# A change to a kernel

A Trainium2 kernel in Tile. Each change is traced through the code before it is run; then its result is given, and at the end why.

## The inputs

From the reference program:

~~~python
D_MODEL = 1024
BATCH = 1
SEQ = 256
DEPTH = 1
MOBA_HEADS = 8
MOBA_HEAD_DIM = 64
MOBA_BLOCK = 256
MOBA_TOPK = 3
MOBA_Q_CHUNK = 64
DIFF_HEADS = 4
DIFF_HEAD_DIM = 64
ATTN_Q_BLOCK = 128
ROPE_THETA = 10000.0
N_GROUPS = 4
EXPERTS_PER_GROUP = 8
N_EXPERTS = N_GROUPS * EXPERTS_PER_GROUP
EXPERT_TOPK = 2
D_EXPERT = 512
NORM_EPS = 1e-6
NEG_INF = -1e30
MOBA_WIDTH = MOBA_HEADS * MOBA_HEAD_DIM
DIFF_QK_WIDTH = DIFF_HEADS * 2 * DIFF_HEAD_DIM
DIFF_V_WIDTH = DIFF_HEADS * 2 * DIFF_HEAD_DIM
_SEGMENTS = (MOBA_WIDTH, MOBA_WIDTH, MOBA_WIDTH, DIFF_QK_WIDTH, DIFF_QK_WIDTH, DIFF_V_WIDTH, D_MODEL, D_MODEL)
IN_WIDTH = sum(_SEGMENTS)
IN_SPLITS = tuple(int(s) for s in np.cumsum(_SEGMENTS)[:-1])
kernel_name = 'hybrid_moba_diffattn_hmoe_adaln'
_drawn_inputs = setup_inputs
def setup_inputs(seed: int = 0) -> dict:
    key = jax.random.key(seed)
    ks = jax.random.split(key, 24)
    D = D_MODEL
    def nrm(k, shape, scale):
        return jax.random.normal(k, shape, jnp.float32) * scale
    return {
        'x': nrm(ks[0], (BATCH, SEQ, D), 1.0),
        'c': nrm(ks[1], (BATCH, D), 1.0),
        'w_ada': nrm(ks[2], (DEPTH, D, 6 * D), 0.5 * D ** -0.5),
        'b_ada': nrm(ks[3], (DEPTH, 6 * D), 0.02),
        'norm1_g': 1.0 + nrm(ks[4], (DEPTH, D), 0.02),
        'w_in': nrm(ks[5], (DEPTH, D, IN_WIDTH), D ** -0.5),
        'lambda_q1': nrm(ks[6], (DEPTH, DIFF_HEAD_DIM), 0.1),
        'lambda_k1': nrm(ks[7], (DEPTH, DIFF_HEAD_DIM), 0.1),
        'lambda_q2': nrm(ks[8], (DEPTH, DIFF_HEAD_DIM), 0.1),
        'lambda_k2': nrm(ks[9], (DEPTH, DIFF_HEAD_DIM), 0.1),
        'diff_subln_g': 1.0 + nrm(ks[10], (DEPTH, 2 * DIFF_HEAD_DIM), 0.02),
        'w_proj_moba': nrm(ks[11], (DEPTH, MOBA_WIDTH, D), MOBA_WIDTH ** -0.5),
        'w_proj_diff': nrm(ks[12], (DEPTH, DIFF_V_WIDTH, D), DIFF_V_WIDTH ** -0.5),
        'w_out': nrm(ks[13], (DEPTH, D, D), D ** -0.5),
        'norm2_g': 1.0 + nrm(ks[14], (DEPTH, D), 0.02),
        'w_group': nrm(ks[15], (DEPTH, D, N_GROUPS), D ** -0.5),
        'b_group': nrm(ks[16], (DEPTH, N_GROUPS), 0.01),
        'w_expert': nrm(ks[17], (DEPTH, D, N_EXPERTS), D ** -0.5),
        'b_expert': nrm(ks[18], (DEPTH, N_EXPERTS), 0.01),
        'w_gate': nrm(ks[19], (DEPTH, N_EXPERTS, D, D_EXPERT), D ** -0.5),
        'w_up': nrm(ks[20], (DEPTH, N_EXPERTS, D, D_EXPERT), D ** -0.5),
        'w_down': nrm(ks[21], (DEPTH, N_EXPERTS, D_EXPERT, D), D_EXPERT ** -0.5),
        'final_g': 1.0 + nrm(ks[22], (D,), 0.02),
    }
def setup_inputs(seed=0):
    import zlib
    import numpy as np
    out = dict(_drawn_inputs(seed))
    spreads = {}
    factors = {'b_ada': 2.98,
     'norm1_g': 7.835,
     'lambda_q1': 64.0,
     'lambda_k1': 5.392,
     'lambda_q2': 4.232,
     'lambda_k2': 8.0,
     'diff_subln_g': 8.0,
     'norm2_g': 5.443,
     'b_group': 8.0,
     'b_expert': 8.0,
     'final_g': 8.065}
    for name, (base, spread) in spreads.items():
        noise = np.random.default_rng([zlib.crc32(name.encode()), seed]).standard_normal(out[name].shape)
        drawn = base * np.exp(spread * noise) if base else spread * noise
        out[name] = jnp.asarray(drawn.astype(out[name].dtype))
    for name, factor in factors.items():
        out[name] = (out[name] * factor).astype(out[name].dtype)
    return out
~~~

## The kernel

This version passes the check below. Parts that the changes do not touch are left out, as marked.

~~~python
from contextlib import ExitStack
import numpy as np
import concourse.bass as bass
import concourse.tile as tile
from concourse import mybir
from concourse.bass import ds
from concourse._compat import with_exitstack
F32 = mybir.dt.float32
F32R = mybir.dt.float32r
BF = mybir.dt.bfloat16
I32 = mybir.dt.int32
U32 = mybir.dt.uint32
AF = mybir.ActivationFunctionType
OP = mybir.AluOpType
AX = mybir.AxisListType
PSUM = bass.MemoryType.PSUM
D = 1024
S = 256
KC = 8
NE = 32
FE = 512
EPS = 1e-6
NEG = -1e30
LAM_INIT = 0.8 - 0.6 * 1.0
SMALL = 5
SLOT = 8192
# ... lines 27 to 33 stand in the diff
PLACES = {"x": 25, "xH": 24, "xL": 23, "xn": 22, "xT": 21, "hT": 20, "wsp0": 14,
          "wsp": 20, "qk": 19, "rope": 18, "omf": 17, "g1b0": 17.5, "g1b1": 17.75, "cs": 13, "mask": 13 + 1 / 8,
          "p": 13 + 2 / 8, "v": 12, "part": 12.5, "pt": 26, "vrow": 26 + 1 / 8, "wrow": 26 + 9 / 16, "brow": 26 + 10 / 16,
          "sig0": 13, "sig1": 18, "omh": 26, "part1": 26.5, "mH": 24, "mL": 23, "x2T": 17, "hid": 26, "hq": 26 + 1 / 8,
          "rows": 26 + 2 / 8}
R_N1, R_B, R_N = 0, 8, 56
R_F, R_N2, R_SUB, R_LAM, R_M = 0, 8, 16, 17, 21
def constants():
    inv = (np.float32(1.0) / (np.float32(10000.0) ** (np.arange(0, 64, 2, dtype=np.float32) / np.float32(64)))).astype(np.float32)
    ang = np.arange(S, dtype=np.float32)[:, None] * inv[None, :]
    cos = np.cos(ang).astype(np.float32)
    sin = np.sin(ang).astype(np.float32)
    c = np.concatenate([cos, cos, -sin, sin], axis=1)
    return np.ascontiguousarray(c.reshape(2, 128, 2, 64).transpose(1, 0, 2, 3))
class Arena:
    def __init__(self, nc, size):
        self.nc = nc
        self.base = (nc.sbuf_base + 31) // 32 * 32
        nc.alloc_sbuf_tensor("arena", [128, self.base - nc.sbuf_base + size], mybir.dt.uint8)
        self.free = [(0, size)]
        self.n = 0
    def at(self, off, shape, dt, name):
        self.n += 1
        cols = int(np.prod(shape))
        t = self.nc.alloc_sbuf_tensor_at(f"{name}_{self.n}", [128, cols], dt, offset=self.base + off).ap()
        if len(shape) > 1:
            names = "abcde"[:len(shape)]
            t = t.rearrange(f"p ({' '.join(names)}) -> p {' '.join(names)}", **dict(zip(names[1:], shape[1:])))
        return t
    def get(self, size, high=False):
        best = None
        for i, (o, n) in enumerate(self.free):
# ... lines 66 to 93 left out
def tile_block(ctx: ExitStack, tc: tile.TileContext, d, out):
    nc = tc.nc
    sp, ve, sc, te, gp = nc.sync, nc.vector, nc.scalar, nc.tensor, nc.gpsimd
    ctx.enter_context(tc.manual_schedule(engines={mybir.EngineType.SP}))
    ar = Arena(nc, int(NSLOT * SLOT))
    cp = ctx.enter_context(tc.tile_pool(name="cp", bufs=1))
# ... lines 100 to 103 left out
    def rt(shape, name, dt=F32):
        return cp.tile([128] + shape, dt, name=name, bufs=1)
    def wk(name):
        return psw.tile([128, 512], F32, tag="wk", name=name)
    def v3(ap, k):
        return ap.rearrange("p (k n) -> p k n", k=k)
    def kp(ap):
        return ap.rearrange("(k p) n -> p k n", p=128)
    def pk(ap):
        return ap.rearrange("(p k) n -> p k n", p=128)
    held = {}
    def room(name, size):
        if name not in held:
            held[name] = ar.take(int(PLACES[name] * SLOT), size) if name in PLACES else ar.get(size, True)
            assert held[name] is not None, (name, ar.free)
    def big(name, shape, dt=F32):
        room(name, 4 * int(np.prod(shape)))
        return ar.at(held[name][0], shape, dt, name)
# ... lines 122 to 124 left out
    def drop(name):
        ar.put(held.pop(name))
    def cut(name, size):
        o, n = held[name]
        held[name] = (o, n - size)
        ar.put((o + n - size, size))
    class Turn:
        def __init__(self, name, size, bufs):
            self.name, self.size, self.bufs, self.i = name, size, bufs, 0
            room(name, size * bufs)
        def new(self, shape, dt=F32, name=None):
# ... lines 136 to 142 stand in the diff
            order.extend((kind, n, h) for h in range(2))
    order.extend([("adc", 1, 0), ("adc", 0, 0)])
    for q in range(4):
        order.extend([("winq", 1, q), ("winq", 0, q)])
        if q < 3:
            order.extend([("adc", 1, q + 1), ("adc", 0, q + 1)])
        order.append(("winq", 2, q))
    for w, aa in UNITS:
# ... lines 151 to 155 left out
    for kind, e in [(kind, e) for e in range(NE - 2) for kind in ("gu", "dn")] + \
            [("gu", NE - 2), ("gu", NE - 1), ("dn", NE - 2), ("dn", NE - 1)]:
        order.extend((kind, e, i) for i in range((2 if kind == "gu" else 1) * (2 if e < SMALL else 1) if (kind, e) != ("dn", NE - 1) else len(LAST)))
    got = {}
    extras = []
    state = {"i": 0, "end": None}
    def feed():
        while wanted:
            name, size = wanted[0]
            r = ar.get(size, True)
            if r is None:
                return
            held[name] = r
            wanted.pop(0)
        while state["i"] < len(order) and (state["i"] == 0 or order[state["i"] - 1] != state["end"]):
            u = order[state["i"]]
            kind, n, h = u
            shape = [4, 512]
            if kind == "gu":
                shape = [2, 2, 512] if n < SMALL else [8, 512]
            elif kind == "adc":
                shape = [8, 256]
# ... lines 178 to 184 stand in the diff
            t = ar.at(r[0], shape, F32, kind)
            rows, cols = slice(512 * h, 512 * h + 512), slice(512 * n, 512 * n + 512)
            if kind == "gu":
                for i, name in enumerate(("w_gate", "w_up")):
                    if n < SMALL:
                        sp.dma_start(t[:, i], pk(d[name][0, n])[:, 2 * h:2 * h + 2, :])
                    elif i == h:
                        sp.dma_start(t, pk(d[name][0, n]))
            elif kind == "adc":
                c = D * n + 256 * h
                sp.dma_start(t, kp(d["w_ada"][0, :, c:c + 256]))
            elif kind == "winq":
                sp.dma_start(t, kp(d["w_in"][0, 256 * h:256 * h + 256, cols]))
# ... lines 198 to 205 stand in the diff
            held[u] = r
            got[u] = t
            state["i"] += 1
            if extras and state["i"] > EXTRAS_AT:
                extras.pop(0)()
            if u == state["end"]:
                return
    def upto(u):
        state["end"] = u
        feed()
    def done(u):
        del got[u]
        drop(u)
    crow = cp.tile([KC, 128], F32, name="crow")
    vrow, wrow = big("vrow", [128])[0:R_N], big("wrow", [128])[0:R_M]
    gp.memset(wrow, 0.0)
    def row_load(eng, dst, n):
        eng.dma_start(dst, d[n].rearrange("(k p) -> k p" if n == "final_g" else "o (k p) -> (o k) p", p=128))
    row_load(sc, crow, "c")
    row_load(sc, vrow[R_N1:R_N1 + 8], "norm1_g")
    row_load(sc, vrow[R_B:R_B + 48], "b_ada")
    x_sb = big("x", [2, D])
    xH, xL = big("xH", [KC, S], F32R), big("xL", [KC, S], F32R)
    xn, xT, hT = big("xn", [2, D]), big("xT", [KC, S]), big("hT", [KC, S])
    for t in range(2):
        sp.dma_start(x_sb[:, t, :], d["x"][0, 128 * t:128 * t + 128, :])
    turns = {"wsp": Turn("wsp0", SLOT, 6)}
    cs = big("cs", [2, 2, 64])
    extras.append(lambda: sp.dma_start(cs, d["consts"]))
    extras.append(lambda: row_load(sp, wrow[R_F:R_F + 8], "final_g"))
    extras.append(lambda: row_load(sp, wrow[R_N2:R_N2 + 8], "norm2_g"))
    extras.append(lambda: sp.dma_start(wrow[R_SUB:R_SUB + 1], d["diff_subln_g"]))
    brow = big("brow", [2, 128])
    extras.append(lambda: sp.dma_start(brow[0:128:32], d["b_ada"][:, 2048:3072].rearrange("o (u i n) -> (o i) u n",
                                                                                         u=2, i=4)))
    for i, n in enumerate(("lambda_q1", "lambda_k1", "lambda_q2", "lambda_k2")):
        extras.append(lambda i=i, n=n: sp.dma_start(wrow[R_LAM + i:R_LAM + i + 1, 0:64], d[n]))
# ... lines 243 to 245 left out
    manual.enter_context(tc.manual_schedule(engines={mybir.EngineType.PE, mybir.EngineType.DVE,
                                                     mybir.EngineType.Activation, mybir.EngineType.Pool}))
    io128 = cp.tile([128, 128], F32, name="io128")
    gp.iota(io128, pattern=[[1, 128]], base=0, channel_multiplier=0, allow_small_or_imprecise_dtypes=True)
    pix = cp.tile([128, 1], F32, name="pix")
    gp.iota(pix, pattern=[[1, 1]], base=0, channel_multiplier=1, allow_small_or_imprecise_dtypes=True)
    ones = cp.tile([128, 128], F32, name="ones")
    ve.memset(ones, 1.0)
    nhalf = cp.tile([128, 1], F32, name="nhalf")
    ve.memset(nhalf, -0.5)
    ident = cp.tile([128, 128], F32, name="ident")
    ve.tensor_scalar(ident, io128, pix, None, op0=OP.is_equal)
# ... lines 258 to 261 left out
    gp.memset(oneb, 1.0)
    def warm(n, ps):
        for _ in range(n):
            te.matmul(ps, oneb, oneb[:, None, :].to_broadcast([128, 4, 128]), start=True, stop=True,
                      skip_group_check=True)
    def rstd(ss, n, name, meanwhile=None):
        w = ss.shape[-1]
# ... lines 269 to 271 left out
        ve.tensor_scalar(m, ss, 1.0 / n, EPS, op0=OP.mult, op1=OP.add)
        gp.tensor_tensor(y, m, nhalf.to_broadcast([128, w]), op=OP.pow)
# ... lines 274 to 281 left out
        ve.tensor_tensor(y, y, u, op=OP.mult)
# ... lines 283 to 287 left out
    def columns(rows, n, name):
        p = wk(name)
        te.transpose(p[:, :n], rows, ident[:n, :n])
        return p[:, :n]
    modT = cp.tile([128, 5, KC], F32, name="modT")
    parts = {}
    turns["part"] = Turn("part", 2048, 2)
    def c32(k):
        return ccol[:, k:k + 1].to_broadcast([128, 32])
    def group_sums(blocks, name):
        r = wk(name)
        for i, b in enumerate(blocks):
            te.transpose(r[:, 128 * i:128 * i + 128], b, ident)
        s4 = small.tile([128, 4], F32, tag="s4", name=name + "s")
        ve.tensor_reduce(s4, r.rearrange("p (i g c) -> p i g c", i=4, g=4)[:, :, :, 0], axis=AX.X, op=OP.add)
        return s4
    def ada_first(q, i):
        if i == 0:
            parts["first"] = turns["part"].new([2, 256])
        w = got[("adc", 1 - i, q)]
# ... lines 308 to 311 left out
        def keep():
            sc.activation(parts["first"][:, i, :], p[:, 0:256], AF.Copy)
        return keep
    def ada_first_sum(q):
        part = parts["first"]
        s4 = group_sums([part[:, i, 128 * j:128 * j + 128] for i in range(2) for j in range(2)], f"adq{q}")
        k = slice(2 * q, 2 * q + 2)
        ve.tensor_tensor(modT[:, 0:2, k], v3(s4, 2), ab[:, 0, :, k], op=OP.mult)
        ve.tensor_tensor(modT[:, 0:2, k], modT[:, 0:2, k], ab[:, 1, :, k], op=OP.add)
    def ada_four(u):
        p = wk(f"ada{u}")
        for h in range(2):
            w = got[("ada", u, h)]
# ... lines 325 to 329 left out
        sc.activation(parts[u], p, AF.Copy)
    def ada_sum(u):
        part = parts.pop(u)
        if u in (4, 5):
            q = wk(f"adaq{u}")
            for i in range(4):
                o, cols = slice(32 * i, 32 * i + 1), slice(128 * i, 128 * i + 128)
                ve.scalar_tensor_tensor(part[o, cols], brow[o, u - 4, :], 32.0, part[o, cols], op0=OP.mult, op1=OP.add)
            te.matmul(q, th.to_broadcast([128, 128]), part, start=True, stop=True)
            sc.activation(g1b[u - 4], q, AF.Copy)
            return
        seg, k = u // 2, slice(4 * (u % 2), 4 * (u % 2) + 4)
        s4 = group_sums([part[:, 128 * i:128 * i + 128] for i in range(4)], f"adaq{u}")
        if seg == 4:
            g = R_N2 + k.start
            ve.tensor_tensor(modT[:, 2, k], s4, wec[:, g:g + 4], op=OP.mult)
            ve.tensor_tensor(modT[:, 2, k], modT[:, 2, k], gb1[:, k], op=OP.add)
        else:
            ve.tensor_tensor(modT[:, {3: 3, 5: 4}[seg], k], s4, vec[:, R_B + 4 * u:R_B + 4 * u + 4], op=OP.add)
    def rows_of(q, i, k0, n, width=128):
        for k in range(n):
            te.matmul(q[:, 128 * k:128 * k + 128], modT[:, i, k0 + k:k0 + k + 1].to_broadcast([128, width]), ident,
                      start=True, stop=True, skip_group_check=True)
    ss1 = cp.tile([128, 2], F32, name="ss1")
    gp.tensor_tensor(ss1[:, 0:1], ones[:, 0:1], nhalf, op=OP.pow)
    warm(5, wk("warm0"))
    sc.activation(ccol, columns(crow, KC, "crow"), AF.Silu)
    warm(2, wk("warm1"))
    xt = [[psa.tile([128, 512], F32, tag="acc", name=f"xt{t}{g}") for g in range(2)] for t in range(2)]
    for t in range(2):
        for g in range(2):
            for i in range(4):
                c = 512 * g + 128 * i
                te.transpose(xt[t][g][:, 128 * i:128 * i + 128], x_sb[:, t, c:c + 128], ident)
    ve.scalar_tensor_tensor(xn[:, 0, :], x_sb[:, 0, :], 1.0, x_sb[:, 0, :], op0=OP.mult, op1=OP.mult,
                            accum_out=ss1[:, 0:1])
    sc.activation(xn[:, 1, :], x_sb[:, 1, :], AF.Square, accum_out=ss1[:, 1:2])
# ... lines 367 to 376 left out
    for t in range(2):
        te.matmul(rsp[:, 128 * t:128 * t + 128], rs1[:, t:t + 1].to_broadcast([128, 128]), ident, start=True, stop=True,
                  skip_group_check=True)
# ... lines 380 to 399 left out
    def piece(acc, chunk, lh, ll, k0, last, ts=(0, 1)):
# ... lines 401 to 408 left out
    def half(acc, u, lh, ll, h, last, tail=False):
# ... lines 410 to 422 left out
    def product(units, lh, ll, name, tail=False):
        acc = accs(name)
        for h, u in enumerate(units):
            last = h == len(units) - 1
# ... lines 427 to 492 left out
    def rope(acc, dst, nm, scale=1.0):
# ... lines 494 to 518 left out
    wec = cp.tile([128, R_M], F32, name="wec")
# ... lines 520 to 533 left out
    def softmax(qk, c, nm):
        s = [wk(f"s{nm}{c}{r}") for r in range(2)]
        for t, cols, keys in TQ:
            for r in range(2):
                rows = slice(64 * r, 64 * r + 64)
# ... lines 539 to 541 left out
        for r in range(2):
            p = p_t.new([384])
            m = small.tile([128, 4], F32, tag="sm", bufs=6, name=f"m{nm}{c}{r}")
            for t, cols, keys in TQ:
                ve.tensor_tensor_reduce(p[:, cols], s[r][:, cols], mask[:, 128 - 128 * t:], 1.0, 3e38, op0=OP.add, op1=OP.min,
                                        accum_out=m[:, t:t + 1])
                sc.activation(p[:, cols], p[:, cols], AF.Exp, bias=m[:, t:t + 1], scale=-1.0,
                              accum_out=m[:, 2 + t:3 + t])
# ... lines 550 to 552 left out
    def transpose_p(p, nm):
# ... lines 554 to 556 left out
        pt = pt_t.new([384])
# ... lines 558 to 588 left out
    for h in range(4):
        (p1, m1), (p2, m2) = softmax(qkd, h, "d")
        ve.tensor_scalar(m2[:, 2:4], m2[:, 2:4], nlam, None, op0=OP.mult)
        for t, cols, keys in TQ:
            ve.tensor_scalar(p1[:, cols], p1[:, cols], m1[:, 2 + t:3 + t], None, op0=OP.mult)
            ve.scalar_tensor_tensor(p1[:, cols], p2[:, cols], m2[:, 2 + t:3 + t], p1[:, cols], op0=OP.mult, op1=OP.add)
        pt = transpose_p(p1, f"d{h}")
# ... lines 596 to 601 left out
    sig = [big("sig0", [2, D])]
    feed()
    def gate(u):
        acc = in_proj(u)
        i, n = (u - 6) // 2, (u - 6) % 2
        for t in range(2):
            sc.activation(sig[i][:, t, 512 * n:512 * n + 512], acc[t], AF.Sigmoid)
# ... lines 609 to 611 left out
    for t in range(2):
        for h in range(4):
            vs = slice(128 * h, 128 * h + 128)
            sc.activation(ods[:, t, vs], od[t][:, vs], AF.Square, accum_out=sd[:, 4 * t + h:4 * t + h + 1])
    rsd = rstd(sd, 128, "rsd")
    omd = ar.at(held["qk"][0], [2, 4, S], F32R, "omd")
    for t in range(2):
        for h in range(4):
            vs = slice(128 * h, 128 * h + 128)
            ve.tensor_scalar(ods[:, t, vs], od[t][:, vs], rsd[:, 4 * t + h:4 * t + h + 1], None, op0=OP.mult)
        p = wk(f"odt{t}")
        for h in range(4):
            te.transpose(p[:, 128 * h:128 * h + 128], ods[:, t, 128 * h:128 * h + 128], ident)
        ts = slice(128 * t, 128 * t + 128)
        sc.activation(omd[:, 0, :, ts], v3(p, 4), AF.Copy, scale=gsub)
        ve.scalar_tensor_tensor(omd[:, 1, :, ts], v3(p, 4), gsub, omd[:, 0, :, ts].bitcast(F32),
# ... lines 628 to 630 left out
    sig.append(big("sig1", [2, D]))
    omh = big("omh", [4, S], F32R)
# ... lines 633 to 637 left out
    oml = ar.at(held["omf"][0], [4, S], F32R, "oml")
    sc.activation(omh, omf, AF.Copy)
# ... lines 640 to 643 left out
    mH, mL = big("mH", [KC, S], F32R), big("mL", [KC, S], F32R)
    feed()
    for n in range(2):
        y = [product([(kind, n, 0)], h, l, f"{kind}{n}")
             for kind, h, l in (("wpm", omh, oml), ("wpd", omd[:, 0], omd[:, 1]))]
        cols = slice(512 * n, 512 * n + 512)
        for t in range(2):
            for b in range(2):
                ve.tensor_tensor(sig[b][:, t, cols], sig[b][:, t, cols], y[b][t], op=OP.mult)
            ve.tensor_tensor(sig[0][:, t, cols], sig[0][:, t, cols], sig[1][:, t, cols], op=OP.add)
            p = wk(f"mt{n}{t}")
            for i in range(4):
                te.transpose(p[:, 128 * i:128 * i + 128], sig[0][:, t, 512 * n + 128 * i:512 * n + 128 * i + 128],
                             ident)
            ts = slice(128 * t, 128 * t + 128)
            sc.activation(mH[:, 4 * n:4 * n + 4, ts], v3(p, 4), AF.Copy)
            ve.tensor_sub(mL[:, 4 * n:4 * n + 4, ts], v3(p, 4), mH[:, 4 * n:4 * n + 4, ts].bitcast(F32))
    for n in ("sig0", "sig1", "omf", "omh", "qk"):
        drop(n)
    x2T = big("x2T", [4, S])
    feed()
    ve.tensor_scalar(modT[:, 2, :], modT[:, 2, :], -0.5, None, op0=OP.mult)
    pick = cp.tile([128, KC], F32, name="pick")
    ve.tensor_scalar(pick, io128[:, 0:128:16], pix, -16.0, op0=OP.subtract, op1=OP.is_gt)
    pick0 = rt([KC], "pick0")
    ve.tensor_scalar(pick0, io128[:, 0:128:16], pix, 0.0, op0=OP.subtract, op1=OP.is_le)
    ve.tensor_tensor(pick, pick, pick0, op=OP.mult)
    ix = ar.at(held["x2T"][0], [8, 8, 16], F32, "ix")
    ve.tensor_copy(ix, ident.rearrange("p (b i) -> p i b", i=8)[:, :, None, :].to_broadcast([128, 8, 8, 16]))
    pp = wk("pp")
    for i in range(8):
        te.matmul(pp[:, 16 * i:16 * i + 16], ix[:, i].rearrange("p a b -> p (a b)"),
                  modT[:, 2:4, :].rearrange("p v k -> p (v k)"), start=True, stop=True)
    pv = pp[:, 0:128].rearrange("p (i v k) -> p v i k", i=8, v=2)
    ve.tensor_tensor(pv, pv, pick[:, None, None, :].to_broadcast([128, 2, 8, 8]), op=OP.mult)
    ve.tensor_reduce(modP, pv, axis=AX.X, op=OP.add)
    iom = cp.tile([128, NE], F32, name="iom")
    gp.iota(iom, pattern=[[1, NE]], base=0, channel_multiplier=0, allow_small_or_imprecise_dtypes=True)
    gof = cp.tile([128, 4, 8], F32, name="gof")
    gp.iota(gof, pattern=[[1, 4], [0, 8]], base=0, channel_multiplier=0, allow_small_or_imprecise_dtypes=True)
    slots = cp.tile([128, 4, 32], F32, name="slots")
    gp.iota(slots, pattern=[[512, 4], [1, 32]], base=0, channel_multiplier=0, allow_small_or_imprecise_dtypes=True)
    slots = slots.rearrange("p a b -> p (a b)")
    e512 = cp.tile([1, NE], BF, name="e512")
    ve.tensor_scalar(e512, iom[0:1, :], 512.0, None, op0=OP.mult)
    trib = cp.tile([128, 128], BF, name="trib")
    ve.tensor_scalar(trib, io128, pix, None, op0=OP.is_gt)
    cb_ps = wk("cb_ps")
    for k in range(KC):
        te.matmul(cb_ps[0:1, 0:40], modT[:, 3, k:k + 1], wge[:, k, :], start=k == 0, stop=k == KC - 1)
    ve.tensor_tensor(bge, cb_ps[0:1, 0:40], bge, op=OP.add)
    for k in range(KC):
        ve.tensor_scalar(wge[:, k, :], wge[:, k, :], modT[:, 2, k:k + 1], None, op0=OP.mult)
# ... lines 697 to 699 left out
    ss2, ms2, m2 = rt([2, 2], "ss2"), rt([2], "ms2"), rt([2], "m2")
    lp = [wk(f"lg{t}") for t in range(2)]
    for n in range(2):
        acc = product([("wo", n, 0), ("wo", n, 1)], mH, mL, f"wo{n}", tail=n == 1)
        cols = slice(512 * n, 512 * n + 512)
        for t in range(2):
            ts = slice(128 * t, 128 * t + 128)
            ve.tensor_tensor(acc[t], acc[t], g1b[n], op=OP.mult)
            ve.tensor_tensor(x_sb[:, t, cols], x_sb[:, t, cols], acc[t], op=OP.add)
            p = wk(f"x2t{t}{n}")
            for i in range(4):
                te.transpose(p[:, 128 * i:128 * i + 128], x_sb[:, t, 512 * n + 128 * i:512 * n + 128 * i + 128], ident)
            sc.activation(acc[t], x_sb[:, t, cols], AF.Square, accum_out=ss2[:, t, n:n + 1])
            if (n, t) == (1, 1):
                ve.tensor_copy(x2T[:, :, ts], v3(p, 4))
            else:
                sc.activation(x2T[:, :, ts], v3(p, 4), AF.Copy)
            for k in range(4 * n, 4 * n + 4):
                te.matmul(lp[t][:, 0:40], x2T[:, k - 4 * n, ts], wge[:, k, :], start=k == 0, stop=k == KC - 1)
            if n == 0:
                ve.tensor_scalar(ms2[:, t:t + 1], ss2[:, t, 0:1], 1.0 / D, EPS, op0=OP.mult, op1=OP.add)
# ... lines 721 to 724 left out
    lg = rt([2, 40], "lg")
    mt = rt([2, NE], "mt", BF)
    idx = rt([2, 2], "idx")
    v8 = rt([2, 8], "v8")
    g8 = rt([2, 8], "g8")
    rs2 = rt([2, 1], "rs2")
    ms = rt([2, 2], "ms")
    pj = rt([NE], "pj")
    pos_ps = wk("pos_ps")
    pos = pos_ps[:, 0:2 * NE].rearrange("p (t n) -> p t n", t=2)
    for t in range(2):
        m, u = m2[:, t:t + 1], rt([2], f"u2{t}")
        r = rs2[:, t, :]
        ve.scalar_tensor_tensor(m, ss2[:, t, 1:2], 1.0 / D, ms2[:, t:t + 1], op0=OP.mult, op1=OP.add)
        gp.tensor_tensor(u[:, 0:1], m, nhalf, op=OP.pow)
# ... lines 740 to 742 left out
        gi = rt([8], f"gi{t}", U32)
        gf = rt([1], f"gf{t}")
# ... lines 745 to 747 left out
        me = rt([NE], f"me{t}")
        ve.tensor_scalar(me, gof.rearrange("p a b -> p (a b)"), gf, NEG, op0=OP.not_equal, op1=OP.mult)
        ve.tensor_tensor(me, me, lg[:, t, 8:40], op=OP.add)
        ei = rt([8], f"ei{t}", U32)
# ... lines 752 to 754 left out
        oh = rt([NE], f"oh{t}")
        ve.tensor_scalar(oh, iom, idx[:, t, 0:1], None, op0=OP.is_equal)
        ve.scalar_tensor_tensor(mt[:, t, :], iom, idx[:, t, 1:2], oh, op0=OP.is_equal, op1=OP.add)
        te.matmul(pos[:, t, :], oneb[0:1, :], e512, start=True, stop=False)
        if t == 1:
            te.matmul(pos[:, t, :], oneb, mt[:, 0, :], start=False, stop=False)
        te.matmul(pos[:, t, :], trib, mt[:, t, :], start=False, stop=True)
        for i in range(2):
# ... lines 763 to 769 stand in the diff
            o = held[piece][0]
            for n, shape in (("t1", [2, width]), ("pr", [2, width]), ("tw", [2, width]), ("xe", [KC, width])):
                setattr(self, n, ar.at(o, shape, F32, n))
                o += 4 * int(np.prod(shape))
            self.outs = piece + "o"
            self.ready = 0
            self.mb = ms if mb is None else mb
            if base and mb is None:
                self.mb = small.tile([128, 2, 2], F32, tag="mb", name=f"mb{base}")
                ve.tensor_scalar(self.mb, ms, -16.0 * base, None, op0=OP.add)
        def out_piece(self):
            o = held[self.outs][0]
            self.pt, self.dq = ar.at(o, [S], F32, "pt"), ar.at(o + 4 * S, [D], F32, "dq")
# ... lines 783 to 788 left out
        def gather(self, s):
# ... lines 790 to 792 left out
            r = ar.at(held["rows"][0], [D], F32, "rows")[0:w]
            for g in range(2):
                p = wk(f"xr{self.base}{s.start}{g}")
                for t in range(2):
                    te.matmul(p[0:w, :], self.pr[:, t, 0:w], x_sb[:, t, 512 * g:512 * g + 512], start=t == 0, stop=t == 1)
                sc.activation(r[:, 512 * g:512 * g + 512], p[0:w, :], AF.Copy)
            q = [wk(f"xe{self.base}{s.start}{i}") for i in range(2)]
            for i in range(KC):
                te.transpose(q[i // 4][:, w * (i % 4):w * (i % 4) + w], r[:, i::8], ident[0:w, 0:w])
# ... lines 802 to 805 left out
        def gather_first(self):
            s = slice(0, 32)
            self.one_hots(s)
            self.ready = s.stop
            p = wk(f"xr{self.base}")
            for t in range(2):
                xp = x_sb[:, t, :].rearrange("p (c i) -> p i c", i=8)
# ... lines 813 to 815 left out
            r = self.tw.rearrange("p t n -> p (t n)")
            sc.activation(r, p[:, 0:256], AF.Copy)
            q = wk(f"xs{self.base}")
            wps = wk("wps")
            warm(2, wps)
            for h in range(2):
                te.transpose(q[:, 128 * h:128 * h + 128], r[:, 128 * h:128 * h + 128], ident)
            src = q[:, 0:256].rearrange("p (h g s) -> p g h s", h=2, g=4)
            xe = self.xe[:, :, s].rearrange("p (g h) s -> p g h s", h=2)
            sc2, sh2 = (modP[:, i, :].rearrange("p (g h) -> p g h", h=2)[:, :, :, None].to_broadcast([128, 4, 2, 32])
                        for i in range(2))
            ve.tensor_tensor(xe, src, sc2, op=OP.mult)
            ve.tensor_tensor(xe, xe, sh2, op=OP.add)
            warm(2, wps)
            self.one_hots(slice(32, 128))
            self.ready = 128
        def weights(self):
            w = self.width
            for t in range(2):
                ve.tensor_scalar(self.tw[:, t, :], slots[:, 0:w], self.mb[:, t, 1:2], wts[:, t, 1:2], op0=OP.is_equal,
# ... lines 836 to 850 stand in the diff
    cur = Batch(0, "batch0")
    room("rows", 4 * D)
    hid_t = Turn("hid", 512, 2)
    hq_t = Turn("hq", 512, 2)
    feed()
    g2g = [None]
    def swiglu(gu, nm):
        hid = hid_t.new([128])
        sc.activation(hid, gu[:, 0:128], AF.Silu)
        ve.tensor_tensor(hid, hid, gu[:, 128:256], op=OP.mult)
        hq = hq_t.new([4, 32])
        ve.transpose(hq, hid.rearrange("p (a b) -> p b a", b=4))
        return hq.rearrange("p a b -> p (a b)")
    def up(gu, xe, w, first, last):
        for j in range(4):
            te.matmul(gu[32 * j:32 * j + 32, 0:256], xe, w[:, :, 128 * j:128 * j + 128], start=first, stop=last)
    def down(dn, hq, w, k):
        for j in range(4):
            te.matmul(dn[32 * j:32 * j + 32, 0:256], hq[:, 32 * k:32 * k + 32], w[:, 256 * j:256 * j + 256],
                      start=k == 0, stop=k == 3)
    def scale_g2(dq, s, dn):
        for j in range(4):
            r = slice(32 * j, 32 * j + 32)
            ve.tensor_tensor(dq[s, 256 * j:256 * j + 256], dn[r, 0:256], g2g[0][r, :], op=OP.mult)
    def hidden(e, b):
        s = slice(32 * (e % 4), 32 * (e % 4) + 32)
        gu = wk(f"gu{e}")
        for q in range(4 if e < SMALL else 2):
            w = got[("gu", e, q)]
            for k in range(2 * q, 2 * q + 2) if e < SMALL else ():
                up(gu, b.xe[:, k, s], w[:, :, k - 2 * q, :], k == 0, k == KC - 1)
            for k in () if e < SMALL else range(KC):
                for j in range(4):
                    te.matmul(gu[32 * j:32 * j + 32, 128 * q:128 * q + 128], b.xe[:, k, s],
                              w[:, k, 128 * j:128 * j + 128], start=k == 0, stop=k == KC - 1)
# ... lines 886 to 892 stand in the diff
            g2g[0] = big("g2g", [256])
            q = wk("g2g")
            for j in range(4):
                rows_of(q[32 * j:32 * j + 32], 4, 2 * j, 2, 32)
            ve.tensor_copy(g2g[0], q[:, 0:256])
        dn = wk(f"dn{e}")
        n = 2 if e < SMALL else 4
        for i in range(4 // n):
            w = got[("dn", e, i)]
            if (e, i) == (0, 0):
                want(b.outs, OUTS)
            for k in range(n * i, n * i + n):
# ... lines 905 to 975 stand in the diff
    def pick_weights():
        ve.tensor_scalar(nmx, g8[:, :, 0:1], -1.0, None, op0=OP.mult)
        for t in range(2):
            sc.activation(rt([4], f"gx{t}"), lg[:, t, 0:4], AF.Exp, bias=nmx[:, t, :], accum_out=gw[:, t, :])
        ve.tensor_tensor(wts[:, :, 1:2], v8[:, :, 1:2], v8[:, :, 0:1], op=OP.subtract)
        sc.activation(wts[:, :, 1:2], wts[:, :, 1:2], AF.Exp)
        ve.scalar_tensor_tensor(wts[:, :, 0:1], wts[:, :, 1:2], 1.0, gw, op0=OP.add, op1=OP.mult)
        ve.reciprocal(wts[:, :, 0:1], wts[:, :, 0:1])
        ve.tensor_tensor(wts[:, :, 1:2], wts[:, :, 1:2], wts[:, :, 0:1], op=OP.mult)
    mo = rt([2, 2], "mo")
    tbi = rt([NOV + 1], "tbi", I32)
    def overflow_rows():
        le = ar.at(held["rows"][0], [NOV * NE + 8 * NE], F32, "le")
        o, le = le[:, NOV * NE:], le[:, 0:NOV * NE].rearrange("p (a b) -> p a b", a=NOV)
        cnt, nch, inc, exc, *oj = (o[:, NE * i:NE * i + NE] for i in range(8))
        cnt_ps = wk("cnt_ps")
        for t in range(2):
            te.matmul(cnt_ps[:, 0:NE], oneb, mt[:, t, :], start=t == 0, stop=t == 1)
        ve.tensor_copy(cnt, cnt_ps[:, 0:NE])
        ve.tensor_scalar(nch, cnt, 32.0, None, op0=OP.is_gt)
        for j in range(2, 8):
            ve.scalar_tensor_tensor(nch, cnt, 32.0 * j, nch, op0=OP.is_gt, op1=OP.add)
        ve.tensor_tensor_scan(inc, ones[:, 0:NE], nch, 0.0, op0=OP.mult, op1=OP.add)
        ve.tensor_tensor(exc, inc, nch, op=OP.subtract)
        tbf = rt([NOV + 1], "tbf")
        ve.tensor_tensor(le[0:1], inc[0:1, None, :].to_broadcast([1, NOV, NE]),
                         io128[0:1, 0:NOV, None].to_broadcast([1, NOV, NE]), op=OP.is_le)
        ve.tensor_reduce(tbf[0:1, 0:NOV], le[0:1], axis=AX.X, op=OP.add)
        ve.tensor_scalar(tbf[0:1, 0:NOV], tbf[0:1, 0:NOV], NE - 1.0, None, op0=OP.min)
        ve.tensor_copy(tbf[0:1, NOV:NOV + 1], inc[0:1, NE - 1:NE])
        ve.tensor_copy(tbi[0:1], tbf[0:1])
        ob = rt([2, 2], "ob")
        for t in range(2):
            for i in range(2):
                ve.scalar_tensor_tensor(oj[2 * t + i], iom, idx[:, t, i:i + 1], exc, op0=OP.is_equal,
                                        op1=OP.mult, accum_out=ob[:, t, i:i + 1])
        po, vd = rt([2, 2], "po"), rt([2, 2], "vd")
        ve.scalar_tensor_tensor(po, idx, -512.0, ms, op0=OP.mult, op1=OP.add)
        ve.scalar_tensor_tensor(mo, ob, 32.0, po, op0=OP.mult, op1=OP.add)
        ve.tensor_scalar(vd, po, 32.0, None, op0=OP.is_ge)
        ve.scalar_tensor_tensor(mo, mo, -31.0, vd, op0=OP.add, op1=OP.mult)
        ve.tensor_scalar(mo, mo, -1.0, None, op0=OP.add)
    def overflow():
        assert state["i"] == len(order)
        wb = big("wb", [2, 1024])
# ... lines 1021 to 1023 left out
        with tc.If(n > 0):
            with tc.For_i(0, n) as i:
                e = sp.value_load(tbi[0:1, ds(i, 1)], min_val=0, max_val=NE - 1)
                b.gather(slice(0, 32))
                b.weights()
                ve.tensor_scalar(mo, mo, -32.0, None, op0=OP.add)
                gu = wk("ogu")
                for k in range(KC):
                    w = v3(wb[:, k % 2, :], 2)
                    for i, name in enumerate(("w_gate", "w_up")):
                        rows = d[name][0, ds(e, 1), :, :]
                        sp.dma_start(w[:, i, :], rows.rearrange("o (p k) n -> (o p) k n", k=8)[:, k, :])
                    up(gu, b.xe[:, k, :], w, k == 0, k == KC - 1)
                hq = swiglu(gu, "o")
                dn = wk("odn")
                for k in range(4):
                    w = wb[:, k % 2, :]
                    rows = d["w_down"][0, ds(e, 1), :, :]
                    sp.dma_start(w, rows.rearrange("o (p k) n -> (o p) k n", k=4)[:, k, :])
                    down(dn, hq, w, k)
                scale_g2(b.dq, slice(0, 32), dn)
                b.combine(slice(0, 32))
# ... lines 1046 to 1049 left out
    first_rows()
    with tc.manual_schedule(engines={mybir.EngineType.PE, mybir.EngineType.DVE}):
        cur.gather_first()
    nxt = None
    for e in range(NE):
        if e % 4 == 0 and e >= 4:
            cur.out_piece()
        if e == OV_AT - 2:
# ... lines 1058 to 1069 stand in the diff
        if e == 0:
            cur.gather(slice(32, 128))
# ... lines 1072 to 1078 stand in the diff
            want("batch1o", OUTS)
        if e % 4 == 2 and e + 4 < NE:
# ... lines 1081 to 1115 stand in the diff
        'b_expert', 'w_gate', 'w_up', 'w_down', 'final_g']
def kernel(**inputs):
    import concourse.bacc as _bacc
    from concourse.bass_utils import run_bass_kernel_spmd as _run
    nc = _bacc.Bacc("TRN2", target_bir_lowering=False, num_devices=1, dynamic_dma_scratch_size=DMA_SCRATCH)
    arrays, aps = {}, {}
    for name in _INS + ["consts"]:
        a = np.ascontiguousarray(inputs[name]) if name != "consts" else constants()
        arrays[f"in_{name}_dram"] = a
        aps[name] = nc.dram_tensor(f"in_{name}_dram", a.shape, mybir.dt.from_np(a.dtype), kind="ExternalInput").ap()
    o = nc.dram_tensor("out_0_dram", (1, S, D), F32, kind="ExternalOutput").ap()
# ... lines 1127 to 1130 left out
~~~

## The check

Each version is built for the chip and then run in the instruction-level simulator with its race detector on. The run must end, and the outputs must be finite and agree with the reference within bounds. A version can fail by a data race, a semaphore race, a deadlock, NaN or inf, wrong values, a read of memory that it has not written, or a refusal by the build. The simulator fills memory that was never written with NaN and refuses most reads of bytes that still belong to an earlier tile. Tile gives a tile its slot at its first write; tiles of one tag take their slots in the order in which the code first writes them, while other ready work may be reordered; a deadlock over slots is found when the kernel is built.

## Change 1, to the kernel above

~~~diff
--- before.py
+++ after.py
@@ -27,7 +27,6 @@
 NSLOT = 26.75
 NOV = 15
 OV_AT = NE - 3
-FGP = 512
 EXTRAS_AT = 2
 UNITS = ((4, (4,)), (3, (5,)), (5, (8,)), (6, (9, 6)), (7, (7,)), (8, (10,)), (9, (11,)))
 DMA_SCRATCH = 1024
@@ -136,7 +135,7 @@
             off = held[self.name][0] + self.size * (self.i % self.bufs)
             self.i += 1
             return ar.at(off, shape, dt, name or self.name)
-    LAST = tuple((256 * i, 256) for i in range(4))
+    LAST = ((0, 3), (3, 1))
     order = []
     def both(kind, *units):
         for n in units:
@@ -178,7 +177,7 @@
             elif kind == "winq":
                 shape = [2, 512]
             elif kind == "dn":
-                shape = [2 if n < SMALL else 4, 1024 if n < NE - 1 else LAST[h][1]]
+                shape = [2 if n < SMALL else 4 if n < NE - 1 else LAST[h][1], 1024]
             r = ar.get(4 * int(np.prod(shape)))
             if r is None:
                 return
@@ -198,8 +197,8 @@
             elif kind == "dn" and n < NE - 1:
                 sp.dma_start(t, pk(d["w_down"][0, n])[:, 2 * h:2 * h + shape[0], :])
             elif kind == "dn":
-                c, w = LAST[h]
-                sp.dma_start(t, pk(d["w_down"][0, n, :, c:c + w]))
+                k, w = LAST[h]
+                sp.dma_start(t, pk(d["w_down"][0, n])[:, k:k + w, :])
             else:
                 src = {"ada": "w_ada", "win": "w_in", "wpm": "w_proj_moba", "wpd": "w_proj_diff", "wo": "w_out"}[kind]
                 sp.dma_start(t, kp(d[src][0, rows, cols]))
@@ -763,7 +762,7 @@
             ve.scalar_tensor_tensor(pj, iom, idx[:, t, i:i + 1], pos[:, t, :],
                                     op0=OP.is_equal, op1=OP.mult, accum_out=ms[:, t, i:i + 1])
     psy = ctx.enter_context(tc.tile_pool(name="psy", bufs=1, space=PSUM, reuse_waits="tile"))
-    y = psy.tile([128, 2, D], F32, name="y")
+    y = psy.tile([128, 4, 2, 256], F32, name="y")
     class Batch:
         def __init__(self, base, piece, mb=None, width=128):
             self.base, self.width = base, width
@@ -836,15 +835,35 @@
                                  op1=OP.mult)
                 ve.scalar_tensor_tensor(self.tw[:, t, :], self.t1[:, t, :], wts[:, t, 0:1], self.tw[:, t, :],
                                         op0=OP.mult, op1=OP.add)
+            if self.base == 32 * (NE - 4):
+                self.pt4 = ar.at(held["tail"][0] + 4 * D, [4, S], F32, "pt4")
+                tw4 = ar.at(held["fo"][0], [2, 4, 4, 32], F32, "tw4")
+                for t in range(2):
+                    sc.activation(tw4[:, t], self.tw[:, t].rearrange("p (i s) -> p i s", i=4)[:, :, None, :]
+                                  .to_broadcast([128, 4, 4, 32]), AF.Copy)
+                for i in range(4):
+                    p = wk(f"pt4{i}")
+                    for t in range(2):
+                        te.transpose(p[:, 128 * t:128 * t + 128], tw4[:, t, i].rearrange("p j s -> p (j s)"), ident)
+                    sc.activation(self.pt4[:, i, :], p[:, 0:256], AF.Copy)
+                return
             p = wk(f"pt{self.base}")
             for t in range(2):
                 te.transpose(p[0:w, 128 * t:128 * t + 128], self.tw[:, t, :], ident)
             sc.activation(self.pt[0:w, :], p[0:w, 0:256], AF.Copy)
-        def combine(self, rows, last=False):
+        def combine(self, rows):
             for t in range(2):
-                for n in range(2):
-                    te.matmul(y[:, t, 512 * n:512 * n + 512], self.pt[rows, 128 * t:128 * t + 128],
-                              self.dq[rows, 512 * n:512 * n + 512], start=False, stop=last, skip_group_check=True)
+                for j in range(4):
+                    te.matmul(y[:, j, t, :], self.pt[rows, 128 * t:128 * t + 128],
+                              self.dq[rows, 256 * j:256 * j + 256], start=False, stop=False, skip_group_check=True)
+        def add(self, i, dn):
+            q = self.dq[:, 256 * i:256 * i + 256]
+            ve.tensor_tensor(q, dn[:, 0:256], g2g[0], op=OP.mult)
+            for t in range(2):
+                for j in range(4):
+                    r = slice(32 * j, 32 * j + 32)
+                    te.matmul(y[:, j, t, :], self.pt4[r, i, 128 * t:128 * t + 128], q[r, :],
+                              start=False, stop=i == 3, skip_group_check=True)
     BATCH, OUTS = 7 * 1024, 5 * 1024
     want("batch0", BATCH)
     feed()
@@ -886,7 +905,7 @@
             done(("gu", e, q))
             feed()
             if e == NE - 1:
-                warm(3, y[:, 0, 0:512])
+                warm(3, wk(f"warm{q}"))
         return swiglu(gu, e)
     def outputs(e, b, hq):
         if e == 0:
@@ -905,71 +924,56 @@
                 down(dn, hq, w[:, k - n * i, :], k)
             done(("dn", e, i))
             feed()
-        if e == NE - 2:
-            warm(4, y[:, 0, 0:512])
         if e == 0:
             b.out_piece()
+        if e >= NE - 4:
+            b.add(e % 4, dn)
+            return
         scale_g2(b.dq, slice(32 * (e % 4), 32 * (e % 4) + 32), dn)
     def last_outputs(hq, b):
         e = NE - 1
-        tail = len(LAST) - 1
-        m3, ss3 = rt([2], "m3"), rt([2, tail + 2], "ss3")
-        ve.memset(ss3[:, :, tail + 1], EPS * D)
-        with tc.manual_schedule(engines={mybir.EngineType.PE, mybir.EngineType.DVE, mybir.EngineType.Activation}):
-            def first(i):
-                c, n = LAST[i]
-                n //= 4
-                dn = wk(f"dn{e}{i}")
-                w = got[("dn", e, i)]
-                for k in range(4):
-                    for j in range(4):
-                        te.matmul(dn[32 * j:32 * j + 32, 0:n], hq[:, 32 * k:32 * k + 32], w[:, k, n * j:n * j + n],
-                                  start=k == 0, stop=k == 3)
-                for j in range(4):
-                    r = slice(32 * j, 32 * j + 32)
-                    ve.tensor_tensor(b.dq[96:128, c + n * j:c + n * j + n], dn[r, 0:n], g2p[r, c // 4:c // 4 + n],
-                                     op=OP.mult)
-            first(0)
-            for i, (c, n) in enumerate(LAST):
-                cols = slice(c, c + n)
-                if i < tail:
-                    first(i + 1)
-                z = [wk(f"z{i}{t}") for t in range(2 if i == tail else 1)]
-                zs = [z[t % len(z)][:, n * t:n * t + n] for t in range(2)]
-                for t in range(2):
-                    te.matmul(zs[t], b.pt[:, 128 * t:128 * t + 128], b.dq[:, cols], start=True, stop=True)
-                if i < tail:
-                    ve.tensor_tensor(fo[:, :, cols], v3(z[0][:, 0:2 * n], 2), ysb[:, :, cols], op=OP.add)
-                for t in range(2):
-                    if i == tail:
-                        ve.tensor_tensor(fo[:, t, cols], zs[t], ysb[:, t, cols], op=OP.add)
-                    if (i, t) == (tail, 1):
-                        ve.scalar_tensor_tensor(junk2[:, 0:n], fo[:, t, cols], 1.0, fo[:, t, cols], op0=OP.mult,
-                                                op1=OP.mult, accum_out=ss3[:, t, i:i + 1])
-                    else:
-                        sc.activation(junk[:, 0:n], fo[:, t, cols], AF.Square, accum_out=ss3[:, t, i:i + 1])
-                if c < FGP:
-                    gp.tensor_tensor(fo[:, :, cols], fo[:, :, cols], fg[:, None, cols].to_broadcast([128, 2, n]),
-                                     op=OP.mult)
-            ve.tensor_reduce(m3, ss3, axis=AX.X, op=OP.add)
-            q3, u3, r3 = rt([2], "q3"), rt([2], "u3"), rt([2], "r3")
-            gp.tensor_tensor(q3, m3, nhalf.to_broadcast([128, 2]), op=OP.pow)
-            for t in range(2):
-                ve.scalar_tensor_tensor(u3[:, t:t + 1], q3[:, t:t + 1], m3[:, t:t + 1], q3[:, t:t + 1], op0=OP.mult,
-                                        op1=OP.mult)
-            for t in range(2):
-                ve.scalar_tensor_tensor(r3[:, t:t + 1], u3[:, t:t + 1], -3.0, q3[:, t:t + 1], op0=OP.add, op1=OP.mult)
-            for t in range(2):
-                r, rows = r3[:, t:t + 1], slice(128 * t, 128 * t + 128)
-                sc.activation(fo[:, t, 0:FGP], fo[:, t, 0:FGP], AF.Copy, scale=r)
-                ve.scalar_tensor_tensor(fo[:, t, FGP:D], fo[:, t, FGP:D], r, fg[:, FGP:D], op0=OP.mult, op1=OP.mult)
-                for cols in (slice(0, FGP), slice(FGP, D)):
-                    sp.dma_start(out[0, rows, cols], fo[:, t, cols])
+        m3, ss3 = rt([2], "m3"), rt([2], "ss3")
+        q3, u3, r3 = rt([2], "q3"), rt([2], "u3"), rt([2], "r3")
+        dn = wk(f"dn{e}")
+        for i, (k0, n) in enumerate(LAST):
+            w = got[("dn", e, i)]
+            for k in range(n):
+                down(dn, hq, w[:, k, :], k0 + k)
+        b.add(3, dn)
+        halves = [slice(512 * n, 512 * n + 512) for n in range(2)]
+        def power(t):
+            i = slice(t, t + 1)
+            ve.tensor_scalar(m3[:, i], ss3[:, i], EPS * D, None, op0=OP.add)
+            gp.tensor_tensor(q3[:, i], m3[:, i], nhalf, op=OP.pow)
+        def newton(t):
+            i = slice(t, t + 1)
+            ve.scalar_tensor_tensor(u3[:, i], q3[:, i], m3[:, i], q3[:, i], op0=OP.mult, op1=OP.mult)
+            ve.scalar_tensor_tensor(r3[:, i], u3[:, i], -3.0, q3[:, i], op0=OP.add, op1=OP.mult)
+        def with_g(t, n):
+            ve.tensor_tensor(v3(fo[:, t, halves[n]], 2), y[:, 2 * n:2 * n + 2, t, :], v3(fg[:, halves[n]], 2),
+                             op=OP.mult)
+        for t in range(2):
+            sc.activation(v3(junk, 4), y[:, :, t, :], AF.Square, accum_out=ss3[:, t:t + 1])
+        with_g(0, 0)
+        with_g(0, 1)
+        power(0)
+        with_g(1, 0)
+        newton(0)
+        power(1)
+        with_g(1, 1)
+        newton(1)
+        for t, n in ((0, 0), (0, 1), (1, 0), (1, 1)):
+            o = fo[:, t, halves[n]]
+            if (t, n) == (1, 1):
+                ve.tensor_scalar(o, o, r3[:, t:t + 1], None, op0=OP.mult)
+            else:
+                sc.activation(o, o, AF.Copy, scale=r3[:, t:t + 1])
+            sp.dma_start(out[0, 128 * t:128 * t + 128, halves[n]], o)
     def first_rows():
         for t in range(2):
-            for n in range(2):
-                te.matmul(y[:, t, 512 * n:512 * n + 512], ident, x_sb[:, t, 512 * n:512 * n + 512],
-                          start=True, stop=False, skip_group_check=True)
+            for j in range(4):
+                te.matmul(y[:, j, t, :], ident, x_sb[:, t, 256 * j:256 * j + 256],
+                          start=t == 0, stop=False, skip_group_check=True)
     wts = rt([2, 2], "wts")
     gw = rt([2, 1], "gw")
     nmx = rt([2, 1], "nmx")
@@ -1058,12 +1062,24 @@
             want("wb", SLOT)
             want("ov", 2 * 1024)
             want("ovo", OUTS)
+        if e == NE - 4:
+            fg, junk = (ar.at(held["tail"][0] + o, [D], F32, "tail") for o in (0, 4 * (D + 4 * S)))
+            fo = big("fo", [2, D])
+            for n in range(2):
+                q = wk(f"fg{n}")
+                for k in range(4):
+                    te.matmul(q[:, 128 * k:128 * k + 128],
+                              wec[:, R_F + 4 * n + k:R_F + 4 * n + k + 1].to_broadcast([128, 128]), ident,
+                              start=True, stop=True, skip_group_check=True)
+                ve.tensor_scalar(fg[:, 512 * n:512 * n + 512], q, -16.0, None, op0=OP.mult)
+            cur.weights()
         hq = hidden(e, cur)
         if e == NE - 2:
-            with tc.manual_schedule(engines={mybir.EngineType.PE}):
+            with tc.manual_schedule(engines={mybir.EngineType.PE, mybir.EngineType.DVE, mybir.EngineType.Activation}):
                 hq, hl = hidden(NE - 1, cur), hq
-                warm(3, y[:, 0, 0:512])
+                warm(3, wk("warm2"))
                 outputs(e, cur, hl)
+                warm(6, wk("warm3"))
                 last_outputs(hq, cur)
             break
         outputs(e, cur, hq)
@@ -1072,7 +1088,7 @@
             pick_weights()
         if e == 4:
             overflow_rows()
-        if e % 4 == 0:
+        if e % 4 == 0 and e < NE - 4:
             cur.weights()
         if e == 1:
             want("batch1", BATCH)
@@ -1081,35 +1097,12 @@
             nxt = Batch(32 * (e + 2), f"batch{(e + 2) // 4 % 2}")
             nxt.gather(slice(0, 128))
         if e == NE - 6:
-            for n, k in (("tail", 4096 + 2048 + 1024), ("fo", SLOT)):
+            for n, k in (("tail", 4 * (2 * D + 4 * S)), ("fo", SLOT)):
                 want(n, k)
-        if e == NE - 4:
-            o = held["tail"][0]
-            fg, junk, junk2, g2p = (ar.at(o + i, [n], F32, "tail")
-                                    for i, n in ((0, D), (4096, 256), (5120, 256), (6144, 256)))
-            fo = big("fo", [2, D])
-            for n in range(2):
-                q = wk(f"fg{n}")
-                for k in range(4):
-                    te.matmul(q[:, 128 * k:128 * k + 128],
-                              wec[:, R_F + 4 * n + k:R_F + 4 * n + k + 1].to_broadcast([128, 128]), ident,
-                              start=True, stop=True, skip_group_check=True)
-                ve.tensor_scalar(fg[:, 512 * n:512 * n + 512], q, -16.0, None, op0=OP.mult)
-            q = wk("g2p")
-            for c, n in LAST:
-                n //= 4
-                for j in range(4):
-                    k, i = divmod(c + n * j, 128)
-                    te.matmul(q[32 * j:32 * j + 32, c // 4:c // 4 + n], modT[:, 4, k:k + 1].to_broadcast([128, 32]),
-                              ident[:, i:i + n], start=True, stop=True, skip_group_check=True)
-            ve.tensor_copy(g2p, q[:, 0:256])
         if e == OV_AT:
             overflow()
-            ysb = ar.at(held["x"][0], [2, D], F32, "ysb")
-            for t in range(2):
-                sc.activation(ysb[:, t, :], y[:, t, :], AF.Copy)
         if e % 4 == 3:
-            cur.combine(slice(0, 128), e == NE - 5)
+            cur.combine(slice(0, 128))
             cur = nxt
 _INS = ['x', 'c', 'w_ada', 'b_ada', 'norm1_g', 'w_in', 'lambda_q1', 'lambda_k1', 'lambda_q2', 'lambda_k2',
         'diff_subln_g', 'w_proj_moba', 'w_proj_diff', 'w_out', 'norm2_g', 'w_group', 'b_group', 'w_expert',
~~~

### Trace

**Step 1. The hunks.**
- H1: `FGP` is removed.
- H2 to H4: `LAST = ((0, 3), (3, 1))`; the last expert's `w_down` comes as two k-slices, [3,1024] and [1,1024].
- H5: `y` becomes [128,4,2,256] f32, PSUM.
- H6: `weights` for base 896 builds `tw4` in "fo" and `pt4` in "tail"; `combine` writes `y[:, j, t, :]`; the new `add` writes `dq` and issues 32-row matmuls into `y`.
- H7: `warm` moves from `y` to a `wk` tile.
- H8: `outputs` calls `add` for e >= 28; `last_outputs` is rewritten and reads `y` directly; `first_rows` uses `start=t == 0`.
- H9: the `fg` block and `cur.weights()` move ahead of `hidden(28)`; the manual schedule is widened; more `warm` calls.
- H10 and H11: the old `cur.weights()` call is limited to `e < NE - 4`; "tail" grows; `g2p` and `ysb` go; `combine` loses `last`.

**Step 2. Banks of `y`.** One j spans 2 x 256 x 4 = 2048 bytes, so j is bank j of the tile, t=0 in columns 0 to 255 and t=1 in 256 to 511. The total stays 8 KiB. Does `first_rows` clear the bits of an open group? At t=0, j=0..3, `start=True` clears the bits of each bank on all four quadrants and writes columns 0 to 255. At t=1, `start=False` finds columns 256 to 511 clear and overwrites. The Trainium skill, "PSUM — Partial Sum Buffer", gives this idiom: the first flag only on the first matmul in the bank, later groups on disjoint columns. Both `warm` calls that wrote `y[:, 0, 0:512]` with `start=True` are gone, so no printed line clears `y` again.

**Step 3. Last expert's loads.** `len(LAST)` is 2, so `order` gets ("dn",31,0) and ("dn",31,1). h=0: shape [3,1024], source `[:, 0:3, :]`. h=1: shape [1,1024], source `[:, 3:4, :]`. For n<5 the shape is [2,1024] and for 5..30 it is [4,1024], as before. In `last_outputs`, `k0 + k` runs 0,1,2 then 3, so `start=k == 0` and `stop=k == 3` each fire once, with the right slice of `hq`.

**Step 4. "tail" and "fo".** "tail" is 4 x (2048 + 1024) = 12288 bytes: `fg` 0 to 4096, `pt4` 4096 to 8192, `junk` from 4 x (1024 + 1024) = 8192 to 12288. The pieces are disjoint and fill it. `tw4` is 2 x 4 x 4 x 32 x 4 = 4096 bytes of the 8192 of "fo". The growth is 5120 bytes. `want` is left out, so whether "tail" is held at e=28 cannot be summed; the use sits one `hidden` and one `outputs` earlier than before, which leaves a possible build failure.

**Step 5. `weights` for base 896.** `32 * (NE - 4)` = 896; the batch made at e=26 has base 32 x 28 = 896 and becomes `cur` after `combine` at e=27. At e=28 `cur.out_piece()` runs first, so `dq` exists. `tw4[:, t]` repeats the 32 slots of expert i four times along j. The transpose of `tw4[:, t, i]` gives partition 32j+s = slot s, columns = tokens of tile t. `pt4[:, i, :]` takes `p[:, 0:256]`, both halves written. `self.pt` is never written for this batch; `combine` would read it at e=31, but the loop breaks at e=30. `fo` is first written by `with_g`, after the `tw4` reads in the code, and under its own name before its reads.

**Step 6. Values in `add`.** `down` puts output columns 256j.. of slot s on partition 32j+s, columns 0 to 255, all 128 partitions. `g2g[0]` has the same layout, from `rows_of(q[32 * j:32 * j + 32], 4, 2 * j, 2, 32)`. `q = dq[:, 256 * i:...]`, i = 0..3, fits [D]; one PSUM input, one SBUF input. Each matmul contracts 32 slots: `pt4[r, i, ...]` [32,128] against `q[r, :]` [32,256], output [128,256] into `y[:, j, t, :]`. Operands both start at partition 32j, so the tile position is legal. The calls are i=0 (e=28), 1 (e=29), 2 (e=30 via `outputs`), 3 (`last_outputs`): each expert once. The arithmetic is right.

**Step 7. Row tiles inside `add`.** Order: t=0: j=0,1,2,3; t=1: j=0,1,2,3. Row tile j writes only bank j. Do two row tiles share a bank within one `add`? No: (t=0,j) and (t=1,j) share bank j and also row tile j. The warning in the PSUM page, that different row tiles may not write one bank at once, is met by this layout. The four banks are in one tile `y`, but distinct.

**Step 8. `add` against `combine`.** `combine(slice(0, 128))` at e=27 uses the full array into every bank; many full-array matmuls of `hidden(28)` and `down` follow, and the `add` matmuls wait on `q`, which waits on `dn`. Matmuls complete in program order according to the Trainium skill, "TensorE: Matmul & The Clock Gate", so completion of `dn` covers earlier-issued ones. This closes.

**Step 9. `overflow` at e=29.** `b.combine(slice(0, 32))` uses row tile 0 and writes all of banks 0..3. `add(1)` precedes it with row tiles 1..3 into banks 1..3. Can they overlap? The `combine` reads `b.dq`, written by `scale_g2` from `odn`, whose matmuls are inside the `If` block, issued after the code before it. Their completion implies completion of `add(1)`. In the other direction `add(2)` reads `q`, made from `dn30`, issued after the block; the same chain orders it. Formerly `ysb` copied `y` here; with it go the Scalar reads of `y` and their waits, and nothing else depended on them. `x_sb` stays untouched.

**Step 10. Accumulation flags.** `stop=False` on all `combine` calls and `stop=i == 3` in `add`; the last flag has no effect on the bits, and `skip_group_check=True` is set on each. Every write after `first_rows` finds bits set and adds.

**Step 11. The tail reading `y`.** Scalar: `sc.activation(v3(junk, 4), y[:, :, t, :], AF.Square, ...)` reads all four banks, [4,256] into [4,256]. Vector: `with_g` reads banks 2n, 2n+1. Is a Scalar read concurrent with a Vector read of one bank? On the chip that pair collides even read against read. All accesses go to the pool tile `y`, outside any critical section, and Tile serializes same-bank pairs of two engines within a tensor. So Square(t=0), Square(t=1), then `with_g(0, 0)` are chained; the same holds against the `add(3)` writes. Under the manual schedule the waits point only backward in code order: `power(0)` needs `ss3[:, 0]`, `newton(0)` needs GpSimd's `q3`, whose input `m3` comes earlier. No cycle forms.

**Step 12. Final numbers.** m = ss + EPS·D; q = m^-0.5; u = q·m·q; r = (u − 3)·q ≈ −2q; `fg` = −16g; the product y·g·32·q equals y·g/rms since sqrt(1024) = 32. `fo[:, t, halves[n]]` matches `y[:, 2n:2n+2, t, :]`, columns 512n onward. GpSimd operands are all SBUF. All four quarters of `out` are stored.

**Step 13. `wk` slots.** The pool's `bufs` is left out. In `hidden(31)`, `gu31` is live while `warm0` and `warm1` are taken; warm tiles have no reader and free at once. `gu30` is read by `swiglu` earlier in code. `dn30`, `warm2`, `warm3`, `dn31` each release through instructions earlier in code order. At most about three are live, against the two `lp` tiles and `p` live together in earlier code.

**Step 14. Weighing.** No step reached a certain fault. Possible ones: arena space for "tail" (step 4), and a bank conflict flagged on `y`. The riskiest new access is the row-tiled `te.matmul(y[:, j, t, :], self.pt4[r, i, ...], q[r, :], ...)`, closed by `y = psy.tile([128, 4, 2, 256], ...)`, which gives each row tile its own bank. The forecast is a pass.

Verdict before the run: it passes the check (chance of passing: 66 in 100).

### Result

The version passed the check. It also gave the right result on a Trainium2 chip.

## Why change 1 passed

A near version failed with a data race:

~~~text
PsumBankConflict: PSUM bank conflict (core 0): PE WRITE(y_2382) and the earlier PE WRITE(y_2382) both use PSUM bank 6, partitions 0-31, and nothing orders them: the earlier instruction is PE instruction #3478 and engine PE is only synchronized with PE instructions through #3475. PSUM collision: two Tensor Engine matmuls from different row tiles (stationary operands at SBUF partitions 32 and 0, tiling mode 32x128) write the same PSUM bank quadrant (partitions 0-127 and 0-127) without ordering. The PE array runs different row tiles of one tiling mode concurrently; on trn2 this is NRT error 1004 (PSUM_COLLISION) at 4 or more fp32 columns per matmul and silently wrong sums at 1-2 columns.
[cut]
~~~

From that version to this one (the hunks that bear on the fault; 2 others are left out):

~~~diff
--- before.py
+++ after.py
@@ -763,5 +763,5 @@
                                     op0=OP.is_equal, op1=OP.mult, accum_out=ms[:, t, i:i + 1])
     psy = ctx.enter_context(tc.tile_pool(name="psy", bufs=1, space=PSUM, reuse_waits="tile"))
-    y = psy.tile([128, 2, D], F32, name="y")
+    y = psy.tile([128, 4, 2, 256], F32, name="y")
     class Batch:
         def __init__(self, base, piece, mb=None, width=128):
@@ -852,16 +852,17 @@
                 te.transpose(p[0:w, 128 * t:128 * t + 128], self.tw[:, t, :], ident)
             sc.activation(self.pt[0:w, :], p[0:w, 0:256], AF.Copy)
-        def combine(self, rows, last=False):
+        def combine(self, rows):
             for t in range(2):
-                for n in range(2):
-                    te.matmul(y[:, t, 512 * n:512 * n + 512], self.pt[rows, 128 * t:128 * t + 128],
-                              self.dq[rows, 512 * n:512 * n + 512], start=False, stop=last, skip_group_check=True)
+                for j in range(4):
+                    te.matmul(y[:, j, t, :], self.pt[rows, 128 * t:128 * t + 128],
+                              self.dq[rows, 256 * j:256 * j + 256], start=False, stop=False, skip_group_check=True)
         def add(self, i, dn):
             q = self.dq[:, 256 * i:256 * i + 256]
             ve.tensor_tensor(q, dn[:, 0:256], g2g[0], op=OP.mult)
-            for j, t in ((0, 0), (2, 0), (1, 1), (3, 1), (0, 1), (2, 1), (1, 0), (3, 0)):
-                r = slice(32 * j, 32 * j + 32)
-                te.matmul(y[:, t, 256 * j:256 * j + 256], self.pt4[r, i, 128 * t:128 * t + 128], q[r, :],
-                          start=False, stop=i == 3, skip_group_check=True)
+            for t in range(2):
+                for j in range(4):
+                    r = slice(32 * j, 32 * j + 32)
+                    te.matmul(y[:, j, t, :], self.pt4[r, i, 128 * t:128 * t + 128], q[r, :],
+                              start=False, stop=i == 3, skip_group_check=True)
     BATCH, OUTS = 7 * 1024, 5 * 1024
     want("batch0", BATCH)
~~~

The riskiest new place is `add`. Its matmuls contract 32 rows from SBUF partition 32j, so each j is a separate PE row tile. The deciding rule is in the Trainium skill, "PSUM — Partial Sum Buffer": two row tiles of one tiling mode writing one bank and quadrant at once collide, and program order does not separate them. The message agrees: error 1004 at 4 or more fp32 columns, and these matmuls write 256.

`y = psy.tile([128, 4, 2, 256], ...)` keeps it right. One j spans 2 x 256 x 4 = 2048 bytes, so `y[:, j, t, :]` puts row tile j in bank j of the tile for both t.

In the near version `y` was [128, 2, D], and `y[:, t, 256 * j:256 * j + 256]` falls in bank 2t + j//2. Its (j, t) order gives banks 0, 1, 2, 3, 2, 3, 0, 1. The third matmul, (1, 1), and the fifth, (0, 1), share tile bank 2 from partitions 32 and 0, the two the message names. They are likely the reported pair: #3478 is third after #3475, and bank 6 fits if `y` starts at bank 4. Reordering spaced them apart but added no wait. The original kernel had no `add`; each `combine` call used one row range for all its matmuls.

The trace in hindsight. Step 7 decided it, on the bank count of step 2: row tile j writes only bank j. Step 2 miscounts: "Both `warm` calls that wrote `y[:, 0, 0:512]`"; there were three (in `hidden`, `outputs` and the main loop), all gone, so the conclusion stands. Step 8 calls the matmuls of `hidden(28)` and `down` "full-array"; they write 32 partitions each, as column tiles. Its closing chain through `dn` and `q` holds. Steps 4 and 13 rested on left-out lines (`want`, the `wk` pool's `bufs`); the pass settles both, and no conflict on `y` was flagged for step 11. No run shows whether the overflow loop of step 9 was entered.

To carry over. When a change adds matmuls whose operands start at different 32-partition offsets and that accumulate into one PSUM tile, compute the bank of every output slice and check that no bank quadrant is written by two row tiles of one tiling mode, unless a wait or an explicit drain lies between. Spacing such matmuls apart in issue order does not order them.
